# A change to a kernel

A Trainium2 kernel in Tile. Each change is traced through the code before it is run; then its result is given, and at the end why.

## The inputs

From the reference program:

~~~python
D_MODEL = 1024
BATCH = 1
SEQ = 256
DEPTH = 2
PLE_DIM = 256
HEAD_DIM = 64
DIFF_HEADS = 4
DIFF_QK = 2 * HEAD_DIM
DIFF_V = 2 * HEAD_DIM
FOX_HEADS = 4
FOX_DIM = HEAD_DIM
RET_HEADS = 4
RET_DIM = HEAD_DIM
WA = DIFF_HEADS * DIFF_V
WB = FOX_HEADS * FOX_DIM
WC = RET_HEADS * RET_DIM
MIX_WIDTH = WA + WB + WC
IN_SIZES = (DIFF_HEADS * DIFF_QK, DIFF_HEADS * DIFF_QK, WA, WB, WB, WB, FOX_HEADS, WC, WC, WC, WC)
IN_COLS = sum(IN_SIZES)
Q_BLOCK = 128
RET_CHUNK = 128
RET_THETA = 10000.0
D_FF_DENSE = 2816
N_EXPERTS = 8
TOP_K = 2
D_FF_EXPERT = 3584
N_DENSE = (DEPTH + 1) // 2
N_MOE = DEPTH // 2
EPS = 1e-6
NEG_INF = -1e30
kernel_name = "hymba_diff_fox_retnet_moe_trunk"
_drawn_inputs = setup_inputs
def setup_inputs(seed: int = 0) -> dict:
    key = jax.random.key(seed)
    ks = jax.random.split(key, 26)
    f32 = jnp.float32
    def nrm(k, shape, scale):
        return jax.random.normal(k, shape, f32) * scale
    def gain(k, shape):
        return 1.0 + 0.05 * jax.random.normal(k, shape, f32)
    return {
        "x": nrm(ks[0], (BATCH, SEQ, D_MODEL), 1.0),
        "p": nrm(ks[1], (DEPTH, BATCH, SEQ, PLE_DIM), 1.0),
        "norm_mix": gain(ks[2], (DEPTH, D_MODEL)),
        "w_in": nrm(ks[3], (DEPTH, D_MODEL, IN_COLS), D_MODEL ** -0.5),
        "b_forget": 3.0 + 0.5 * jax.random.normal(ks[4], (DEPTH, FOX_HEADS), f32),
        "lambda_q1": nrm(ks[5], (DEPTH, HEAD_DIM), 0.1),
        "lambda_k1": nrm(ks[6], (DEPTH, HEAD_DIM), 0.1),
        "lambda_q2": nrm(ks[7], (DEPTH, HEAD_DIM), 0.1),
        "lambda_k2": nrm(ks[8], (DEPTH, HEAD_DIM), 0.1),
        "diff_subln": gain(ks[9], (DEPTH, DIFF_V)),
        "ret_gn": gain(ks[10], (DEPTH, WC)),
        "w_out": nrm(ks[11], (DEPTH, MIX_WIDTH, D_MODEL), MIX_WIDTH ** -0.5),
        "norm_ffn": gain(ks[12], (DEPTH, D_MODEL)),
        "dense_w_gate": nrm(ks[13], (N_DENSE, D_MODEL, D_FF_DENSE), D_MODEL ** -0.5),
        "dense_w_up": nrm(ks[14], (N_DENSE, D_MODEL, D_FF_DENSE), D_MODEL ** -0.5),
        "dense_w_down": nrm(ks[15], (N_DENSE, D_FF_DENSE, D_MODEL), D_FF_DENSE ** -0.5),
        "router": nrm(ks[16], (N_MOE, D_MODEL, N_EXPERTS), D_MODEL ** -0.5),
        "moe_w_gate": nrm(ks[17], (N_MOE, N_EXPERTS, D_MODEL, D_FF_EXPERT), D_MODEL ** -0.5),
        "moe_w_up": nrm(ks[18], (N_MOE, N_EXPERTS, D_MODEL, D_FF_EXPERT), D_MODEL ** -0.5),
        "moe_w_down": nrm(ks[19], (N_MOE, N_EXPERTS, D_FF_EXPERT, D_MODEL), D_FF_EXPERT ** -0.5),
        "ple_norm": gain(ks[20], (DEPTH, D_MODEL)),
        "ple_gate": nrm(ks[21], (DEPTH, D_MODEL, D_MODEL), D_MODEL ** -0.5),
        "ple_proj": nrm(ks[22], (DEPTH, PLE_DIM, D_MODEL), PLE_DIM ** -0.5),
        "final_norm": gain(ks[23], (D_MODEL,)),
    }
def setup_inputs(seed=0):
    import zlib
    import numpy as np
    out = dict(_drawn_inputs(seed))
    spreads = {}
    factors = {'ple_norm': 4.411}
    for name, (base, spread) in spreads.items():
        noise = np.random.default_rng([zlib.crc32(name.encode()), seed]).standard_normal(out[name].shape)
        drawn = base * np.exp(spread * noise) if base else spread * noise
        out[name] = __import__('jax').numpy.asarray(drawn.astype(out[name].dtype))
    for name, factor in factors.items():
        out[name] = (out[name] * factor).astype(out[name].dtype)
    return out
~~~

## The kernel

This version passes the check below. Parts that the changes do not touch are left out, as marked.

~~~python
import math
from contextlib import ExitStack
import numpy as np
import concourse.bass as bass
import concourse.tile as tile
from concourse import mybir
from concourse.bass import ds
from concourse._compat import with_exitstack
FT = mybir.dt.float32
FR = mybir.dt.float32r
I32 = mybir.dt.int32
AF = mybir.ActivationFunctionType
OP = mybir.AluOpType
PSUM = bass.MemoryType.PSUM
D = 1024
S = 256
NT = 2
KD = D // 128
DEPTH = 2
PLE = 256
FD = 2816
FE = 3584
NE = 8
CAP = 128
EPS = 1e-6
NEG = -1e30
QA, KA, VA, QB, KB, VB, FB, QC, KC, VC, GC, END = 0, 512, 1024, 1536, 1792, 2048, 2304, 2308, 2564, 2820, 3076, 3332
_WIDTHS = [("ident", 128), ("mask", 384), ("tri", 128), ("cos", 256), ("sin", 256), ("decay", 4 * 256),
           ("slots", 128), ("below", 64), ("crow", 3), ("experts", 8)]
_AT = {}
# ... lines 31 to 34 left out
NCONST = _n
WMAX = 8 * 260
def _constants():
    c = np.zeros((128, NCONST), np.float32)
    def put(name, a):
        lo, hi = _AT[name]
        c[:, lo:hi] = np.asarray(a, np.float64).reshape(128, hi - lo)
# ... lines 42 to 53 left out
        for w, sc in ((0, 1.0), (1, 0.125)):
# ... lines 55 to 76 left out
def hymba_trunk(ctx: ExitStack, tc: tile.TileContext, A: dict, out: bass.AP, stop=None, cap=CAP, dump=None):
    nc = tc.nc
    V, G, ACT, PE = nc.vector, nc.gpsimd, nc.scalar, nc.tensor
    pool = lambda name, bufs=1, **k: ctx.enter_context(tc.tile_pool(name=name, bufs=bufs, **k))
    scoped = lambda name, bufs=1, side="left": tc.tile_pool(name=name, bufs=bufs, side=side, reuse_waits="tile")
    cp = pool("consts")
    small = pool("small", 4)
    psum = pool("psum", 4, space=PSUM)
    gp = pool("gains", 1)
    def mmtile():
        return psum.tile([128, 512], FT, name="mm", tag="mm")
    def aux():
        return psum.tile([128, 512], FT, name="aux", tag="aux")
    h = cp.tile([128, NT, D], FT, name="h")
    ident = cp.tile([128, 128], FT, name="ident")
    mhalf = cp.tile([128, 8], FT, name="mhalf")
    G.memset(mhalf, -0.5)
    ones = cp.tile([128, 128], FT, name="ones")
    G.memset(ones, 1.0)
    C = {}
    def load(t, src):
        nc.sync.dma_start(t, src)
        return t
    def const(name, p):
        lo, hi = _AT[name]
        C[name] = load(p.tile([128, hi - lo], FT, name="c_" + name), A["consts"][:, lo:hi])
        return C[name]
    def bcast(row, n, p, name, **k):
        return load(p.tile([128, n], FT, name=name, **k),
                    bass.AP(tensor=row.tensor, offset=row.offset, ap=[[0, 128], [1, n]]))
    load(h[:, 0], A["x"][0, :128, :])
    gain_0 = bcast(A["norm_mix"][0], D, gp, "gain")
    load(ident, A["consts"][:, _AT["ident"][0]:_AT["ident"][1]])
    load(h[:, 1], A["x"][0, 128:, :])
    work = pool("work", 1)
    class Ring:
        def __init__(self, p, raw, parts):
            self.p, self.raw, self.parts = p, raw, parts
            self.more, self.n = None, 0
        def widen(self, p, raw):
            self.more, self.extra, self.n = p, raw, 0
        def unit(self, src, nk, n):
            p, bufs = self.p, self.raw
            if self.more is not None:
                at, all_ = self.n % (self.raw + self.extra), self.raw + self.extra
                if (at + 1) * self.extra // all_ > at * self.extra // all_:
                    p, bufs = self.more, self.extra
                self.n += 1
            r = p.tile([128, WMAX], FT, name="raw", tag="raw", bufs=bufs)
            v = r[:, :nk * n].rearrange("p (k n) -> p k n", k=nk)
            load(v, src.rearrange("(k p) n -> p k n", p=128))
            hi = self.p.tile([128, WMAX], FR, name="whi", tag="whi", bufs=self.parts)
            lo = self.p.tile([128, WMAX], FR, name="wlo", tag="wlo", bufs=self.parts)
            hv = hi[:, :nk * n].rearrange("p (k n) -> p k n", k=nk)
            lv = lo[:, :nk * n].rearrange("p (k n) -> p k n", k=nk)
            for k in (slice(0, nk // 2), slice(nk // 2, nk)):
                ACT.copy(hv[:, k], v[:, k])
                V.tensor_tensor(lv[:, k], v[:, k], hv[:, k].bitcast(FT), op=OP.subtract)
            return hv, lv
    def mm(o, a, b, start, stop):
        PE.matmul(o, a, b, start=start, stop=stop, skip_group_check=True)
    def tok_mm(o, x, ks, unit, n0, n, t, start, stop):
        xh, xl = x
        wh, wl = unit
        r = slice(t * 128, (t + 1) * 128)
        for j, k in enumerate(ks):
            mm(o, xh[:, k, r], wh[:, j, n0:n0 + n], start and j == 0, False)
            mm(o, xl[:, k, r], wh[:, j, n0:n0 + n], False, False)
        for j, k in enumerate(ks):
            mm(o, xh[:, k, r], wl[:, j, n0:n0 + n], False, stop and j == len(ks) - 1)
    def col_mm(o, x, ks, unit, c0, start, stop):
        xh, xl = x
        wh, wl = unit
        c = slice(c0, c0 + 128)
        for j, k in enumerate(ks):
            mm(o, wh[:, j, c], xh[:, k, :], start and j == 0, False)
            mm(o, wh[:, j, c], xl[:, k, :], False, False)
        for j, k in enumerate(ks):
            mm(o, wl[:, j, c], xh[:, k, :], False, stop and j == len(ks) - 1)
    def split(hi, lo, src):
        ACT.copy(hi, src)
        V.tensor_tensor(lo, src, hi.bitcast(FT), op=OP.subtract)
    def rsqrt_mean(ss, n, scale=1.0):
        v = small.tile([128, 8], FT, name="rs_v")
        r = small.tile([128, 8], FT, name="rs_r")
        G.tensor_scalar(v[:, :n], ss, scale, EPS, op0=OP.mult, op1=OP.add)
        G.tensor_tensor(r[:, :n], v[:, :n], mhalf[:, :n], op=OP.pow)
        return r
    HALF = (slice(0, 512), slice(512, 1024))
    sums = {}
    def squares(t, n):
        if t not in sums:
            sums[t] = small.tile([128, 2], FT, name="rms_ss")
        sq = work.tile([128, 512], FT, name="sq")
        ACT.activation(sq, h[:, t, HALF[n]], AF.Square, accum_out=sums[t][:, n:n + 1])
    def add_h(t, n, a):
        V.tensor_tensor(h[:, t, HALF[n]], h[:, t, HALF[n]], a, op=OP.add)
        squares(t, n)
    def rms_rows(t, g, o, done=None):
        ss = sums.pop(t)
        tot = small.tile([128, 1], FT, name="rms_tot")
        G.tensor_tensor(tot, ss[:, 0:1], ss[:, 1:2], op=OP.add)
        r = rsqrt_mean(tot, 1, 1.0 / D)
        for n in range(2):
            V.scalar_tensor_tensor(o[:, HALF[n]], h[:, t, HALF[n]], r[:, :1], g[:, HALF[n]], op0=OP.mult, op1=OP.mult)
            if done:
                done(n)
    def turn(src, x, t, k0=0, n=4):
        ps = aux()
        for j in range(n):
            PE.transpose(ps[:, j * 128:(j + 1) * 128], src[:, j * 128:(j + 1) * 128], ident)
        v = ps[:, :n * 128].rearrange("p (k n) -> p k n", k=n)
        r = slice(t * 128, (t + 1) * 128)
        split(x[0][:, k0:k0 + n, r], x[1][:, k0:k0 + n, r], v)
    def gain(row):
        return bcast(row, D, gp, "gain")
    def new_x(p):
        xh = p.tile([128, KD, S], FR, name="xh", tag="xh")
        xl = p.tile([128, KD, S], FR, name="xl", tag="xl")
        return xh, xl
    def norm_turned(p, xnp, g):
        x = new_x(p)
        for t in range(NT):
            xn = xnp.tile([128, D], FT, name="xn", tag="xn")
            rms_rows(t, g, xn, lambda n: turn(xn[:, HALF[n]], x, t, 4 * n))
        return x
    for t in range(NT):
        for n in range(2):
            squares(t, n)
    def mixer(i, ring, xp, xnp, mp, wk):
        win = A["w_in"][i]
        g = gain_0 if i == 0 else gain(A["norm_mix"][i])
        x = norm_turned(xp, xnp, g)
        lam_init = 0.8 - 0.6 * math.exp(-0.3 * i)
        K = {}
        def tok_chunks(*chunks):
            work = []
            for c0, n, evict in chunks:
                if n > 260:
                    us = [(ring.unit(win[kk * 512:(kk + 1) * 512, c0:c0 + n], 4, n), range(4 * kk, 4 * kk + 4))
                          for kk in range(2)]
                else:
                    us = [(ring.unit(win[:, c0:c0 + n], 8, n), range(8))]
                work.append((n, evict, us))
                constants(c0)
            for t in range(NT):
                for n, evict, us in work:
                    ps = mmtile()
                    for j, (u, ks) in enumerate(us):
                        tok_mm(ps[:, :n], x, ks, u, 0, n, t, j == 0, j == len(us) - 1)
                    evict(t, ps)
        def constants(c0):
            if c0 == VB:
                if i == 0:
                    const("tri", cp)
                K["crow"] = const("crow", mp)
                K["cos"], K["sin"] = const("cos", mp), const("sin", mp)
            elif c0 == QC:
                K["mask"] = const("mask", mp)
                K["decay"] = const("decay", mp)
            elif c0 == VC:
                K["rgn"] = bcast(A["ret_gn"][i], 256, mp, "rgn")
                diff_lambda()
        def col_half(c0, o, half):
            u = ring.unit(win[:, c0 + half * 256:c0 + half * 256 + 256], 8, 256)
            for j in range(2):
                ps = mmtile()
                col_mm(ps[:, :S], x, range(8), u, j * 128, True, True)
                ACT.copy(o[:, 2 * half + j], ps[:, :S])
        otok = [xnp.tile([128, D], FT, name="xn", tag="xn") for t in range(NT)]
        def softmax_head(q, k, s, extra=None):
# ... lines 248 to 252 left out
            nz = wk.tile([128, 384], FT, name="nz")
            nm = small.tile([128, 2], FT, name="nm")
# ... lines 255 to 257 left out
            e = wk.tile([128, 384], FT, name="e", bufs=6)
# ... lines 259 to 262 left out
        def turn_w(w):
            ps = aux()
            for j in range(3):
                PE.transpose(ps[:, j * 128:(j + 1) * 128], w[:, j * 128:(j + 1) * 128], ident)
            wt = wk.tile([128, 384], FT, name="wt")
            ACT.copy(wt, ps[:, :384])
            return wt
        def av(o, wt, v, c0, n):
            c = slice(c0, c0 + n)
            mm(o[:, 0], wt[:, :128], v[:, 0, c], True, True)
            mm(o[:, 1], wt[:, 128:256], v[:, 0, c], True, False)
            mm(o[:, 1], wt[:, 256:], v[:, 1, c], False, True)
        va = mp.tile([128, NT, 512], FT, name="va")
        qa = mp.tile([128, 4, S], FT, name="qa")
        ka = mp.tile([128, 4, S], FT, name="ka")
        def diff_lambda():
            lq = mp.tile([128, 4, 64], FT, name="lq")
# ... lines 280 to 284 left out
            ls = small.tile([128, 2], FT, name="ls")
            le = small.tile([128, 2], FT, name="le")
            nlam = mp.tile([128, 1], FT, name="nlam")
            lj = wk.tile([128, 64], FT, name="lj", bufs=1)
# ... lines 289 to 294 left out
        def diff_scores(p):
            s = small.tile([128, 4], FT, name="ds")
# ... lines 297 to 308 left out
        def diff_out(p):
# ... lines 310 to 313 left out
            ss = small.tile([128, 2], FT, name="dss")
            for t in range(NT):
                sq = wk.tile([128, 128], FT, name="sq", bufs=1)
# ... lines 317 to 321 left out
        vb = mp.tile([128, NT, 256], FT, name="vb")
        fb = mp.tile([128, NT, 4], FT, name="fb")
        qkb = mp.tile([128, 4, S], FT, name="qkb")
        def vb_evict(t, ps):
            ACT.copy(vb[:, t], ps[:, :256])
            V.tensor_tensor(fb[:, t], ps[:, 256:260], bf, op=OP.add)
        def fox_rows():
            fz = small.tile([128, NT, 4], FT, name="fz", bufs=1)
            fe = small.tile([128, NT, 4], FT, name="fe", bufs=1)
# ... lines 331 to 336 left out
            sp = wk.tile([128, 2, NT, 4, 32], FT, name="rot_a", bufs=1)
# ... lines 338 to 342 left out
            for z in range(2):
# ... lines 344 to 349 left out
                rh = wk.tile([128, S], FR, name="row_h", bufs=1)
                row = mp.tile([128, S], FR, name=f"row{z}")
                ACT.copy(rh, ps[:, :S])
                rt = wk.tile([128, S], FT, name="row_t", bufs=1)
# ... lines 354 to 356 left out
        def fox_scores(hd):
            r = slice(64 * (hd % 2), 64 * (hd % 2) + 64)
            rr = slice(32 * hd, 32 * hd + 4)
            s = small.tile([128, 2], FT, name="fs", bufs=4)
            e = softmax_head(qkb[r, hd // 2], qkb[r, 2 + hd // 2], s, (K["row", 0][rr], K["row", 1][rr]))
            V.reciprocal(s, s)
            K["e", hd] = e, s
        def fox_out(hd):
            e, s = K.pop(("e", hd))
            wt = turn_w(e)
            ps = aux()
            o = ps[:, :128].rearrange("p (t n) -> p t n", t=NT)
            av(o, wt, vb, hd * 64, 64)
            for t in range(NT):
                V.tensor_scalar(otok[t][:, 512 + hd * 64:576 + hd * 64], o[:, t], s[:, t:t + 1], None, op0=OP.mult)
        qkc = mp.tile([128, 4, S], FT, name="qkc")
        vc = mp.tile([128, NT, 256], FT, name="vc")
        gc = mp.tile([128, NT, 256], FT, name="gc")
        oc = mp.tile([128, NT * 4, 64], FT, name="oc")
        def rotate(t, ps):
# ... lines 377 to 379 left out
            a = wk.tile([128, 2, 4, 64], FT, name="rot_a", bufs=1)
            b = wk.tile([128, 2, 4, 64], FT, name="rot_b", bufs=1)
# ... lines 382 to 393 left out
        def ret_scores(hd):
            dec = K["decay"].rearrange("p (h n) -> p h n", h=4)
            r = slice(64 * (hd % 2), 64 * (hd % 2) + 64)
            q, k = qkc[r, hd // 2], qkc[r, 2 + hd // 2]
            ps = aux()
            mm(ps[:, :256], k[:, :128], q, True, True)
            mm(ps[:, 256:384], k[:, 128:], q[:, 128:], True, True)
            at = wk.tile([128, 384], FT, name="at", bufs=4)
            V.tensor_tensor(at[:, :256], ps[:, :256], dec[:, hd], op=OP.mult)
            V.tensor_tensor(at[:, 256:], ps[:, 256:384], dec[:, hd, :128], op=OP.mult)
            K["at", hd] = at
        def ret_out():
# ... lines 406 to 410 left out
            mu = small.tile([128, 8], FT, name="mu", bufs=1)
# ... lines 412 to 414 left out
            sq = wk.tile([128, 2, 4, 64], FT, name="rot_b", bufs=1).rearrange("p w h d -> p (w h) d")
            ACT.activation(sq, oc, AF.Square)
            va8 = small.tile([128, 8], FT, name="va8", bufs=1)
# ... lines 418 to 423 left out
        def gc_evict(t, ps):
            ACT.activation(gc[:, t], ps[:, :256], AF.Silu)
# ... lines 426 to 458 left out
        for t in range(NT):
            V.tensor_tensor(otok[t][:, 768:], oc[:, 4 * t:4 * t + 4].rearrange("p g n -> p (g n)"), gc[:, t],
                            op=OP.mult)
        wout = A["w_out"][i]
        y = [[mmtile() for n in range(2)] for t in range(NT)]
        ox = new_x(xp)
        ks_ = (4, 6, 0, 2)
        for k in ks_:
            u = ring.unit(wout[k * 128:(k + 2) * 128, :], 2, D)
            for t in range(NT):
                turn(otok[t][:, k * 128:(k + 2) * 128], ox, t, k, 2)
                for n in range(2):
                    tok_mm(y[t][n], ox, range(k, k + 2), u, n * 512, 512, t, k == ks_[0], k == ks_[-1])
                    if k == ks_[-1]:
                        add_h(t, n, y[t][n])
    def ple_rows(i, ring, pp, wk):
        pt = wk.tile([128, NT, PLE], FT, name="ptok", bufs=1)
        for t in range(NT):
            load(pt[:, t], A["p"][i, 0, t * 128:(t + 1) * 128, :])
        px = (wk.tile([128, 2, S], FR, name="pxh", bufs=1), wk.tile([128, 2, S], FR, name="pxl", bufs=1))
        for t in range(NT):
            turn(pt[:, t], px, t, 0, 2)
        u = ring.unit(A["ple_proj"][i], 2, D)
        for t in range(NT):
            for n in range(2):
                ps = mmtile()
                tok_mm(ps, px, range(2), u, n * 512, 512, t, True, True)
                ACT.copy(pp[:, t, n * 512:(n + 1) * 512], ps)
    def ple(i, ring, xp, xnp, pp, wk):
        g = gain(A["ple_norm"][i])
        x = norm_turned(xp, xnp, g)
        w = A["ple_gate"][i]
        for n in range(2):
            us = [ring.unit(w[kk * 512:(kk + 1) * 512, n * 512:(n + 1) * 512], 4, 512) for kk in range(2)]
            for t in range(NT):
                ps = mmtile()
                for kk in range(2):
                    tok_mm(ps, x, range(4 * kk, 4 * kk + 4), us[kk], 0, 512, t, kk == 0, kk == 1)
                c = slice(n * 512, (n + 1) * 512)
                sg = wk.tile([128, 512], FT, name="ple_sg")
                ACT.activation(sg, ps, AF.Sigmoid)
                V.tensor_tensor(sg, sg, pp[:, t, c], op=OP.mult)
                add_h(t, n, sg)
    def dense(ring, xp, xnp, fp, between):
        g = gain(A["norm_ffn"][0])
        x = norm_turned(xp, xnp, g)
        wg, wu, wd = A["dense_w_gate"][0], A["dense_w_up"][0], A["dense_w_down"][0]
        y = [[aux() for n in range(2)] for t in range(NT)]
        NF = FD // 256
        prev = None
        def down(f, hx):
            u = ring.unit(wd[f * 256:(f + 1) * 256, :], 2, D)
            for t in range(NT):
                for n in range(2):
                    tok_mm(y[t][n], hx, range(2), u, n * 512, 512, t, f == 0, f == NF - 1)
                    if f == NF - 1:
                        add_h(t, n, y[t][n])
        for f in range(NF):
# ... lines 517 to 519 left out
            hx = (fp.tile([128, 2, S], FR, name="hh"), fp.tile([128, 2, S], FR, name="hl"))
            if f == 0:
                for t in range(NT):
                    for z in range(2):
                        tok_mm(ps[t][:, z * 256:(z + 1) * 256], x, range(8), us[z], 0, 256, t, True, True)
            else:
                for z in range(2):
                    for j in range(2):
                        col_mm(ps[j][:, z * 256:(z + 1) * 256], x, range(8), us[z], j * 128, True, True)
            for j in range(2):
                sg = fp.tile([128, S], FT, name="sg")
                ACT.activation(sg, ps[j][:, :256], AF.Silu)
                V.tensor_tensor(sg, sg, ps[j][:, 256:], op=OP.mult)
                if f == 0:
                    turn(sg, hx, j, 0, 2)
                else:
                    split(hx[0][:, j], hx[1][:, j], sg)
            if f > 0:
                down(f - 1, prev)
            prev = hx
        down(NF - 1, prev)
        between()
    def moe(ring, ep, between):
        g = gain(A["norm_ffn"][1])
        xrow = ep.tile([128, NT, D], FT, name="xrow", bufs=1)
        rt = ep.tile([128, KD, NE], FT, name="router", bufs=1)
        load(rt, A["router"][0].rearrange("(k p) e -> p k e", p=128))
        slots = const("slots", ep)
        below = const("below", ep).rearrange("p (e j) -> p e j", e=NE)
        lg = ep.tile([128, NT, NE], FT, name="lg", bufs=1)
        rank = ep.tile([128, NT, NE], FT, name="rank", bufs=1)
        sel = ep.tile([128, NT, NE], FT, name="sel", bufs=1)
        gate = ep.tile([128, NT, NE], FT, name="gate", bufs=1)
        slot = ep.tile([128, NT, NE], FT, name="slot", bufs=1)
        s1 = ep.tile([128, 4], FT, name="s1", bufs=1)
        for t in range(NT):
            xn = xrow[:, t]
            xt = ep.tile([128, KD, 128], FT, name="xt_e", tag=("yxh", "yxl")[t], bufs=1)
            def turned(n):
                ps = aux()
                for j in range(4):
                    PE.transpose(ps[:, j * 128:(j + 1) * 128], xn[:, (4 * n + j) * 128:(4 * n + j + 1) * 128], ident)
                ACT.copy(xt[:, 4 * n:4 * n + 4], ps.rearrange("p (k n) -> p k n", k=4))
            rms_rows(t, g, xn, turned)
            ps = aux()
            for k in range(KD):
                mm(ps[:, :NE], xt[:, k], rt[:, k], k == 0, k == KD - 1)
            l = lg[:, t]
            V.tensor_copy(l, ps[:, :NE])
            cmp = ep.tile([128, 2, NE, NE], FT, name="cmp", bufs=2)
            lj = l[:, None, :].to_broadcast([128, NE, NE])
            li = l[:, :, None].to_broadcast([128, NE, NE])
            V.tensor_tensor(cmp[:, 0], lj, li, op=OP.is_gt)
            V.tensor_tensor(cmp[:, 1], lj, li, op=OP.is_equal)
            V.tensor_tensor(cmp[:, 1], cmp[:, 1], below, op=OP.mult)
            V.tensor_tensor(cmp[:, 0], cmp[:, 0], cmp[:, 1], op=OP.add)
            V.tensor_reduce(rank[:, t], cmp[:, 0], axis=mybir.AxisListType.X, op=OP.add)
            V.tensor_scalar(sel[:, t], rank[:, t], 2.0, None, op0=OP.is_lt)
            V.tensor_reduce(s1[:, t:t + 1], l, axis=mybir.AxisListType.X, op=OP.max, negate=True)
            ex = ep.tile([128, NE], FT, name="ex", bufs=2)
            ACT.activation(ex, l, AF.Exp, bias=s1[:, t:t + 1])
            V.scalar_tensor_tensor(ex, ex, 1.0, sel[:, t], op0=OP.mult, op1=OP.mult, accum_out=s1[:, 2 + t:3 + t])
            V.reciprocal(s1[:, 2 + t:3 + t], s1[:, 2 + t:3 + t])
            V.tensor_scalar(gate[:, t], ex, s1[:, 2 + t:3 + t], None, op0=OP.mult)
        between()
        ps = aux()
        tri = C["tri"]
        mm(ps[:, :NE], tri, sel[:, 0], True, True)
        mm(ps[:, NE:2 * NE], ones[:, :128], sel[:, 0], True, False)
        mm(ps[:, NE:2 * NE], tri, sel[:, 1], False, True)
        mm(ps[:, 2 * NE:3 * NE], ones[:, :128], sel[:, 0], True, False)
        mm(ps[:, 2 * NE:3 * NE], ones[:, :128], sel[:, 1], False, True)
        for t in range(NT):
            V.tensor_tensor(slot[:, t], sel[:, t], ps[:, t * NE:(t + 1) * NE], op=OP.mult)
        V.tensor_scalar(slot, slot, -1.0, None, op0=OP.add)
        cmax = ep.tile([128, 1], FT, name="cmax", bufs=1)
        cmax_i = ep.tile([1, 1], I32, name="cmax_i", bufs=1)
        V.tensor_reduce(cmax, ps[:, 2 * NE:3 * NE], axis=mybir.AxisListType.X, op=OP.max)
        V.tensor_copy(cmax_i, cmax[0:1])
        wg, wu, wd = A["moe_w_gate"][0], A["moe_w_up"][0], A["moe_w_down"][0]
        NF = FE // 512
        def rows(w, e, r0, n, c):
            if isinstance(e, int):
                return w[e, r0:r0 + n, c]
            return w[ds(e, 1), r0:r0 + n, c].rearrange("o r c -> (o r) c")
        def prepare(col, n):
            pe = ep.tile([128, NT, 128], FT, name="pe")
            for t in range(NT):
                if n < 128:
                    V.memset(pe[:, t, n:], 0.0)
                V.tensor_scalar(pe[:, t, :n], slots[:, :n], col(t), None, op0=OP.is_equal)
            xg = (ep.tile([128, KD, 128], FR, name="xgh"), ep.tile([128, KD, 128], FR, name="xgl"))
            for k0 in (0, 4):
                ps = aux()
                for j in range(4):
                    k = k0 + j
                    for t in range(NT):
                        mm(ps[:, j * 128:(j + 1) * 128], xrow[:, t, k * 128:(k + 1) * 128], pe[:, t],
                           t == 0, t == NT - 1)
                split(xg[0][:, k0:k0 + 4], xg[1][:, k0:k0 + 4], ps.rearrange("p (k n) -> p k n", k=4))
            ps = aux()
            for t in range(NT):
                PE.transpose(ps[:, t * 128:(t + 1) * 128], pe[:, t], ident)
            pt = ep.tile([128, NT, 128], FR, name="pt")
            ACT.copy(pt, ps[:, :256].rearrange("p (t n) -> p t n", t=NT))
            return xg, pt
        def gate_up(e, f, xg):
            c = slice(f * 512, (f + 1) * 512)
            ps = []
            for w in (wg, wu):
                p1 = mmtile()
                for kk in range(2):
                    u = ring.unit(rows(w, e, kk * 512, 512, c), 4, 512)
                    tok_mm(p1, xg, range(4 * kk, 4 * kk + 4), u, 0, 512, 0, kk == 0, kk == 1)
                ps.append(p1)
            sg = ep.tile([128, 512], FT, name="sg")
            ACT.activation(sg, ps[0], AF.Silu)
            V.tensor_tensor(sg, sg, ps[1], op=OP.mult)
            return sg
        def down(e, f, sg, y):
            hx = (ep.tile([128, 4, 128], FR, name="hxh"), ep.tile([128, 4, 128], FR, name="hxl"))
            turn(sg, hx, 0, 0)
            for kk in range(2):
                u = ring.unit(rows(wd, e, f * 512 + kk * 256, 256, slice(0, D)), 2, D)
                for n in range(2):
                    tok_mm(y[n], (hx[0][:, 2 * kk:2 * kk + 2], hx[1][:, 2 * kk:2 * kk + 2]), range(2), u, n * 512,
                           512, 0, f == 0 and kk == 0, f == NF - 1 and kk == 1)
        def scatter(y, pt, gcol):
            yx = (ep.tile([128, D], FR, name="yxh", tag="yxh", bufs=1), ep.tile([128, D], FR, name="yxl", tag="yxl", bufs=1))
            for n in range(2):
                c = slice(n * 512, (n + 1) * 512)
                split(yx[0][:, c], yx[1][:, c], y[n])
            for t in range(NT):
                for n in range(2):
                    c = slice(n * 512, (n + 1) * 512)
                    ps = aux()
                    for z in range(2):
                        mm(ps, pt[:, t], yx[z][:, c], z == 0, z == 1)
                    V.scalar_tensor_tensor(h[:, t, c], ps, gcol(t), h[:, t, c], op0=OP.mult, op1=OP.add)
        class Job:
            def __init__(self, e, col, n, gcol):
                self.e, self.col, self.n, self.gcol = e, col, n, gcol
                self.y = None
            def prepare(self):
                self.xg, self.pt = prepare(self.col, self.n)
            def down(self, f, sg):
                if f == 0:
                    self.y = [aux() for n in range(2)]
                down(self.e, f, sg, self.y)
                if f == NF - 1:
                    scatter(self.y, self.pt, self.gcol)
        def run(jobs):
            jobs[0].prepare()
            pend = None
            for n, job in enumerate(jobs):
                for f in range(NF):
                    sg = gate_up(job.e, f, job.xg)
                    if pend is not None:
                        pend[0].down(*pend[1:])
                    pend = (job, f, sg)
                    if f == NF - 3 and n + 1 < len(jobs):
                        jobs[n + 1].prepare()
            pend[0].down(*pend[1:])
        run([Job(e, lambda t, e=e: slot[:, t, e:e + 1], cap, lambda t, e=e: gate[:, t, e:e + 1]) for e in range(NE)])
        experts = const("experts", ep)
        ei = ep.tile([128, 1], FT, name="ei", bufs=1)
        hot = ep.tile([128, NE], FT, name="hot", bufs=1)
        se = ep.tile([128, NT, 2], FT, name="se", bufs=1)
        V.memset(ei, 0.0)
        n_max = nc.values_load(cmax_i[0:1, 0:1], min_val=0, max_val=S)
        with tc.If(n_max > cap):
            with tc.For_i(0, NE, 1) as e:
                V.tensor_scalar(hot, experts, ei, None, op0=OP.is_equal)
                V.tensor_scalar(ei, ei, 1.0, None, op0=OP.add)
                for t in range(NT):
                    for z, src in ((0, slot), (1, gate)):
                        hj = ep.tile([128, NE], FT, name="hj", bufs=2)
                        V.scalar_tensor_tensor(hj, hot, 1.0, src[:, t], op0=OP.mult, op1=OP.mult,
                                               accum_out=se[:, t, z:z + 1])
                for s0 in range(cap, S, 128):
                    sc = ep.tile([128, NT], FT, name="sc", bufs=2)
                    V.tensor_scalar(sc, se[:, :, 0], float(-s0), None, op0=OP.add)
                    run([Job(e, lambda t: sc[:, t:t + 1], min(128, S - s0), lambda t: se[:, t, 1:2])])
    def store():
        for t in range(NT):
            nc.sync.dma_start(out[0, t * 128:(t + 1) * 128, :], h[:, t])
    ring = Ring(pool("ring"), 4, 3)
    with scoped("xt", 2, "right") as xp, scoped("xn", 2, "right") as xnp:
        for i in range(DEPTH):
            with scoped(f"mix{i}") as mp, scoped(f"mixw{i}", 2) as wk:
                mixer(i, ring, xp, xnp, mp, wk)
            if stop == f"mix{i}":
                return store()
            if i == 0:
                with scoped("ffn", 2) as fp, scoped("ple0") as pl:
                    pp = pl.tile([128, NT, D], FT, name="pp")
                    dense(ring, xp, xnp, fp, lambda: ple_rows(0, ring, pp, fp))
                    if stop == "ffn0":
                        return store()
                    ple(0, ring, xp, xnp, pp, fp)
                    if stop == "ple0":
                        return store()
    with scoped("ringB") as rp, scoped("ple1") as pl:
        ring.widen(rp, 5)
        pp = pl.tile([128, NT, D], FT, name="pp")
        with scoped("moe", 2, "right") as ep:
            moe(ring, ep, lambda: ple_rows(1, ring, pp, ep))
        if stop == "moe":
            return store()
        with scoped("xt1", 1, "right") as xp, scoped("xn1", 2, "right") as xnp:
            for t in range(NT):
                for n in range(2):
                    squares(t, n)
            ple(1, ring, xp, xnp, pp, xnp)
            g = gain(A["final_norm"])
            for t in range(NT):
                o = xnp.tile([128, D], FT, name="xn", tag="xn")
                rms_rows(t, g, o, lambda n: nc.sync.dma_start(out[0, t * 128:(t + 1) * 128, HALF[n]], o[:, HALF[n]]))
_INS = ['x', 'p', 'norm_mix', 'w_in', 'b_forget', 'lambda_q1', 'lambda_k1', 'lambda_q2', 'lambda_k2', 'diff_subln',
        'ret_gn', 'w_out', 'norm_ffn', 'dense_w_gate', 'dense_w_up', 'dense_w_down', 'router', 'moe_w_gate',
        'moe_w_up', 'moe_w_down', 'ple_norm', 'ple_gate', 'ple_proj', 'final_norm']
_OUTS = [((1, S, D), 'float32')]
def kernel(**inputs):
    import concourse.bacc as _bacc
    from concourse.bass_utils import run_bass_kernel_spmd as _run
    nc = _bacc.Bacc("TRN2", target_bir_lowering=False, num_devices=1)
    arrays, aps = {}, {}
    for name in _INS + ["consts"]:
        a = _constants() if name == "consts" else np.ascontiguousarray(inputs[name])
        arrays[f"in_{name}_dram"] = a
        aps[name] = nc.dram_tensor(f"in_{name}_dram", a.shape, mybir.dt.from_np(a.dtype), kind="ExternalInput").ap()
    shape, dtype = _OUTS[0]
    o = nc.dram_tensor("out_0_dram", shape, mybir.dt.from_np(np.dtype(dtype)), kind="ExternalOutput").ap()
# ... lines 753 to 757 left out
~~~

## The check

Each version is built for the chip and then run in the instruction-level simulator with its race detector on. The run must end, and the outputs must be finite and agree with the reference within bounds. A version can fail by a data race, a semaphore race, a deadlock, NaN or inf, wrong values, a read of memory that it has not written, or a refusal by the build. The simulator fills memory that was never written with NaN and refuses most reads of bytes that still belong to an earlier tile. Tile gives a tile its slot at its first write; tiles of one tag take their slots in the order in which the code first writes them, while other ready work may be reordered; a deadlock over slots is found when the kernel is built.

## Change 1, to the kernel above

~~~diff
--- before.py
+++ after.py
@@ -104,10 +104,17 @@
     def bcast(row, n, p, name, **k):
         return load(p.tile([128, n], FT, name=name, **k),
                     bass.AP(tensor=row.tensor, offset=row.offset, ap=[[0, 128], [1, n]]))
-    load(h[:, 0], A["x"][0, :128, :])
-    gain_0 = bcast(A["norm_mix"][0], D, gp, "gain")
+    HALF = (slice(0, 512), slice(512, 1024))
+    def load_x(t):
+        for n in range(2):
+            load(h[:, t, HALF[n]], A["x"][0, t * 128:(t + 1) * 128, HALF[n]])
+    g_row = gp.tile([128, D], FT, name="gain")
+    load(g_row[0:1], A["norm_mix"][0:1])
+    load_x(0)
     load(ident, A["consts"][:, _AT["ident"][0]:_AT["ident"][1]])
-    load(h[:, 1], A["x"][0, 128:, :])
+    gain_0 = [aux() for n in range(2)]
+    for n in range(2):
+        PE.matmul(gain_0[n], ones[0:1], g_row[0:1, HALF[n]], start=True, stop=True)
     work = pool("work", 1)
     class Ring:
         def __init__(self, p, raw, parts):
@@ -115,7 +122,7 @@
             self.more, self.n = None, 0
         def widen(self, p, raw):
             self.more, self.extra, self.n = p, raw, 0
-        def unit(self, src, nk, n):
+        def fetch(self, src, nk, n, pieces=1):
             p, bufs = self.p, self.raw
             if self.more is not None:
                 at, all_ = self.n % (self.raw + self.extra), self.raw + self.extra
@@ -124,7 +131,13 @@
                 self.n += 1
             r = p.tile([128, WMAX], FT, name="raw", tag="raw", bufs=bufs)
             v = r[:, :nk * n].rearrange("p (k n) -> p k n", k=nk)
-            load(v, src.rearrange("(k p) n -> p k n", p=128))
+            w = src.rearrange("(k p) n -> p k n", p=128)
+            for j in range(pieces):
+                k = slice(j * nk // pieces, (j + 1) * nk // pieces)
+                load(v[:, k], w[:, k])
+            return v, nk, n
+        def unit(self, src, nk, n):
+            v, nk, n = self.fetch(src, nk, n) if not isinstance(src, tuple) else src
             hi = self.p.tile([128, WMAX], FR, name="whi", tag="whi", bufs=self.parts)
             lo = self.p.tile([128, WMAX], FR, name="wlo", tag="wlo", bufs=self.parts)
             hv = hi[:, :nk * n].rearrange("p (k n) -> p k n", k=nk)
@@ -162,7 +175,6 @@
         G.tensor_scalar(v[:, :n], ss, scale, EPS, op0=OP.mult, op1=OP.add)
         G.tensor_tensor(r[:, :n], v[:, :n], mhalf[:, :n], op=OP.pow)
         return r
-    HALF = (slice(0, 512), slice(512, 1024))
     sums = {}
     def squares(t, n):
         if t not in sums:
@@ -178,9 +190,11 @@
         G.tensor_tensor(tot, ss[:, 0:1], ss[:, 1:2], op=OP.add)
         r = rsqrt_mean(tot, 1, 1.0 / D)
         for n in range(2):
-            V.scalar_tensor_tensor(o[:, HALF[n]], h[:, t, HALF[n]], r[:, :1], g[:, HALF[n]], op0=OP.mult, op1=OP.mult)
+            gn = g[n] if isinstance(g, list) else g[:, HALF[n]]
+            V.scalar_tensor_tensor(o[:, HALF[n]], h[:, t, HALF[n]], r[:, :1], gn, op0=OP.mult, op1=OP.mult)
             if done:
                 done(n)
+        return r
     def turn(src, x, t, k0=0, n=4):
         ps = aux()
         for j in range(n):
@@ -200,10 +214,7 @@
             xn = xnp.tile([128, D], FT, name="xn", tag="xn")
             rms_rows(t, g, xn, lambda n: turn(xn[:, HALF[n]], x, t, 4 * n))
         return x
-    for t in range(NT):
-        for n in range(2):
-            squares(t, n)
-    def mixer(i, ring, xp, xnp, mp, wk):
+    def mixer(i, ring, xp, xnp, mp, wk, first=None, after=None):
         win = A["w_in"][i]
         g = gain_0 if i == 0 else gain(A["norm_mix"][i])
         x = norm_turned(xp, xnp, g)
@@ -216,7 +227,8 @@
                     us = [(ring.unit(win[kk * 512:(kk + 1) * 512, c0:c0 + n], 4, n), range(4 * kk, 4 * kk + 4))
                           for kk in range(2)]
                 else:
-                    us = [(ring.unit(win[:, c0:c0 + n], 8, n), range(8))]
+                    src = first if first is not None and c0 == VB else win[:, c0:c0 + n]
+                    us = [(ring.unit(src, 8, n), range(8))]
                 work.append((n, evict, us))
                 constants(c0)
             for t in range(NT):
@@ -471,6 +483,8 @@
                     tok_mm(y[t][n], ox, range(k, k + 2), u, n * 512, 512, t, k == ks_[0], k == ks_[-1])
                     if k == ks_[-1]:
                         add_h(t, n, y[t][n])
+                        if after:
+                            after(t, n)
     def ple_rows(i, ring, pp, wk):
         pt = wk.tile([128, NT, PLE], FT, name="ptok", bufs=1)
         for t in range(NT):
@@ -540,10 +554,8 @@
         down(NF - 1, prev)
         between()
     def moe(ring, ep, between):
-        g = gain(A["norm_ffn"][1])
+        g = gain_1
         xrow = ep.tile([128, NT, D], FT, name="xrow", bufs=1)
-        rt = ep.tile([128, KD, NE], FT, name="router", bufs=1)
-        load(rt, A["router"][0].rearrange("(k p) e -> p k e", p=128))
         slots = const("slots", ep)
         below = const("below", ep).rearrange("p (e j) -> p e j", e=NE)
         lg = ep.tile([128, NT, NE], FT, name="lg", bufs=1)
@@ -553,19 +565,12 @@
         slot = ep.tile([128, NT, NE], FT, name="slot", bufs=1)
         s1 = ep.tile([128, 4], FT, name="s1", bufs=1)
         for t in range(NT):
-            xn = xrow[:, t]
-            xt = ep.tile([128, KD, 128], FT, name="xt_e", tag=("yxh", "yxl")[t], bufs=1)
-            def turned(n):
-                ps = aux()
-                for j in range(4):
-                    PE.transpose(ps[:, j * 128:(j + 1) * 128], xn[:, (4 * n + j) * 128:(4 * n + j + 1) * 128], ident)
-                ACT.copy(xt[:, 4 * n:4 * n + 4], ps.rearrange("p (k n) -> p k n", k=4))
-            rms_rows(t, g, xn, turned)
             ps = aux()
             for k in range(KD):
-                mm(ps[:, :NE], xt[:, k], rt[:, k], k == 0, k == KD - 1)
+                mm(ps[:, :NE], hT[:, k, t * 128:(t + 1) * 128], rg[:, k], k == 0, k == KD - 1)
+            r = rms_rows(t, g, xrow[:, t])
             l = lg[:, t]
-            V.tensor_copy(l, ps[:, :NE])
+            V.tensor_scalar(l, ps[:, :NE], r[:, :1], None, op0=OP.mult)
             cmp = ep.tile([128, 2, NE, NE], FT, name="cmp", bufs=2)
             lj = l[:, None, :].to_broadcast([128, NE, NE])
             li = l[:, :, None].to_broadcast([128, NE, NE])
@@ -581,7 +586,6 @@
             V.scalar_tensor_tensor(ex, ex, 1.0, sel[:, t], op0=OP.mult, op1=OP.mult, accum_out=s1[:, 2 + t:3 + t])
             V.reciprocal(s1[:, 2 + t:3 + t], s1[:, 2 + t:3 + t])
             V.tensor_scalar(gate[:, t], ex, s1[:, 2 + t:3 + t], None, op0=OP.mult)
-        between()
         ps = aux()
         tri = C["tri"]
         mm(ps[:, :NE], tri, sel[:, 0], True, True)
@@ -639,12 +643,13 @@
         def down(e, f, sg, y):
             hx = (ep.tile([128, 4, 128], FR, name="hxh"), ep.tile([128, 4, 128], FR, name="hxl"))
             turn(sg, hx, 0, 0)
-            for kk in range(2):
-                u = ring.unit(rows(wd, e, f * 512 + kk * 256, 256, slice(0, D)), 2, D)
-                for n in range(2):
-                    tok_mm(y[n], (hx[0][:, 2 * kk:2 * kk + 2], hx[1][:, 2 * kk:2 * kk + 2]), range(2), u, n * 512,
-                           512, 0, f == 0 and kk == 0, f == NF - 1 and kk == 1)
-        def scatter(y, pt, gcol):
+            us = [None, None]
+            for kk, n in ((0, 0), (0, 1), (1, 0), (1, 1)) if f < NF - 1 else ((0, 0), (1, 0), (0, 1), (1, 1)):
+                if us[kk] is None:
+                    us[kk] = ring.unit(rows(wd, e, f * 512 + kk * 256, 256, slice(0, D)), 2, D)
+                tok_mm(y[n], (hx[0][:, 2 * kk:2 * kk + 2], hx[1][:, 2 * kk:2 * kk + 2]), range(2), us[kk], n * 512,
+                       512, 0, f == 0 and kk == 0, f == NF - 1 and kk == 1)
+        def scatter(y, pt, gcol, last):
             yx = (ep.tile([128, D], FR, name="yxh", tag="yxh", bufs=1), ep.tile([128, D], FR, name="yxl", tag="yxl", bufs=1))
             for n in range(2):
                 c = slice(n * 512, (n + 1) * 512)
@@ -656,9 +661,12 @@
                     for z in range(2):
                         mm(ps, pt[:, t], yx[z][:, c], z == 0, z == 1)
                     V.scalar_tensor_tensor(h[:, t, c], ps, gcol(t), h[:, t, c], op0=OP.mult, op1=OP.add)
+                    if last:
+                        squares(t, n)
+        between()
         class Job:
-            def __init__(self, e, col, n, gcol):
-                self.e, self.col, self.n, self.gcol = e, col, n, gcol
+            def __init__(self, e, col, n, gcol, last=False):
+                self.e, self.col, self.n, self.gcol, self.last = e, col, n, gcol, last
                 self.y = None
             def prepare(self):
                 self.xg, self.pt = prepare(self.col, self.n)
@@ -667,8 +675,8 @@
                     self.y = [aux() for n in range(2)]
                 down(self.e, f, sg, self.y)
                 if f == NF - 1:
-                    scatter(self.y, self.pt, self.gcol)
-        def run(jobs):
+                    scatter(self.y, self.pt, self.gcol, self.last)
+        def run(jobs, at=None, overflow=None):
             jobs[0].prepare()
             pend = None
             for n, job in enumerate(jobs):
@@ -677,37 +685,68 @@
                     if pend is not None:
                         pend[0].down(*pend[1:])
                     pend = (job, f, sg)
+                    if f == 0 and n == at:
+                        overflow()
                     if f == NF - 3 and n + 1 < len(jobs):
                         jobs[n + 1].prepare()
             pend[0].down(*pend[1:])
-        run([Job(e, lambda t, e=e: slot[:, t, e:e + 1], cap, lambda t, e=e: gate[:, t, e:e + 1]) for e in range(NE)])
         experts = const("experts", ep)
         ei = ep.tile([128, 1], FT, name="ei", bufs=1)
         hot = ep.tile([128, NE], FT, name="hot", bufs=1)
         se = ep.tile([128, NT, 2], FT, name="se", bufs=1)
-        V.memset(ei, 0.0)
-        n_max = nc.values_load(cmax_i[0:1, 0:1], min_val=0, max_val=S)
-        with tc.If(n_max > cap):
-            with tc.For_i(0, NE, 1) as e:
-                V.tensor_scalar(hot, experts, ei, None, op0=OP.is_equal)
-                V.tensor_scalar(ei, ei, 1.0, None, op0=OP.add)
-                for t in range(NT):
-                    for z, src in ((0, slot), (1, gate)):
-                        hj = ep.tile([128, NE], FT, name="hj", bufs=2)
-                        V.scalar_tensor_tensor(hj, hot, 1.0, src[:, t], op0=OP.mult, op1=OP.mult,
-                                               accum_out=se[:, t, z:z + 1])
-                for s0 in range(cap, S, 128):
-                    sc = ep.tile([128, NT], FT, name="sc", bufs=2)
-                    V.tensor_scalar(sc, se[:, :, 0], float(-s0), None, op0=OP.add)
-                    run([Job(e, lambda t: sc[:, t:t + 1], min(128, S - s0), lambda t: se[:, t, 1:2])])
+        def overflow():
+            V.memset(ei, 0.0)
+            n_max = nc.values_load(cmax_i[0:1, 0:1], min_val=0, max_val=S)
+            with tc.If(n_max > cap):
+                with tc.For_i(0, NE, 1) as e:
+                    V.tensor_scalar(hot, experts, ei, None, op0=OP.is_equal)
+                    V.tensor_scalar(ei, ei, 1.0, None, op0=OP.add)
+                    for t in range(NT):
+                        for z, src in ((0, slot), (1, gate)):
+                            hj = ep.tile([128, NE], FT, name="hj", bufs=2)
+                            V.scalar_tensor_tensor(hj, hot, 1.0, src[:, t], op0=OP.mult, op1=OP.mult,
+                                                   accum_out=se[:, t, z:z + 1])
+                    for s0 in range(cap, S, 128):
+                        sc = ep.tile([128, NT], FT, name="sc", bufs=2)
+                        V.tensor_scalar(sc, se[:, :, 0], float(-s0), None, op0=OP.add)
+                        run([Job(e, lambda t: sc[:, t:t + 1], min(128, S - s0), lambda t: se[:, t, 1:2])])
+        run([Job(e, lambda t, e=e: slot[:, t, e:e + 1], cap, lambda t, e=e: gate[:, t, e:e + 1], e == NE - 1)
+             for e in range(NE)], NE // 2, overflow)
     def store():
         for t in range(NT):
             nc.sync.dma_start(out[0, t * 128:(t + 1) * 128, :], h[:, t])
     ring = Ring(pool("ring"), 4, 3)
+    first = ring.fetch(A["w_in"][0][:, VB:VB + 260], 8, 260, 2)
+    load_x(1)
+    for t in range(NT):
+        for n in range(2):
+            squares(t, n)
+    hT = rg = gain_1 = None
+    def scaled_router():
+        g = gain(A["norm_ffn"][1])
+        rt = load(cp.tile([128, KD, NE], FT, name="router"), A["router"][0].rearrange("(k p) e -> p k e", p=128))
+        ps = aux()
+        for k in range(KD):
+            PE.matmul(ps[:, k:k + 1], g[0:1, k * 128:(k + 1) * 128], ones[0:1, 0:1], start=True, stop=True,
+                      skip_group_check=True)
+        V.tensor_tensor(rt, rt, ps[:, :KD, None].to_broadcast([128, KD, NE]), op=OP.mult)
+        return g, rt
+    def turn_h(t, n):
+        ps = aux()
+        for j in range(4):
+            k = 4 * n + j
+            PE.transpose(ps[:, j * 128:(j + 1) * 128], h[:, t, k * 128:(k + 1) * 128], ident)
+        ACT.copy(hT[:, 4 * n:4 * n + 4, t * 128:(t + 1) * 128], ps.rearrange("p (k n) -> p k n", k=4))
     with scoped("xt", 2, "right") as xp, scoped("xn", 2, "right") as xnp:
         for i in range(DEPTH):
             with scoped(f"mix{i}") as mp, scoped(f"mixw{i}", 2) as wk:
-                mixer(i, ring, xp, xnp, mp, wk)
+                def after(t, n):
+                    nonlocal hT, rg, gain_1
+                    if hT is None:
+                        hT = xp.tile([128, KD, S], FT, name="hT", tag="xh")
+                        gain_1, rg = scaled_router()
+                    turn_h(t, n)
+                mixer(i, ring, xp, xnp, mp, wk, first if i == 0 else None, after if i == DEPTH - 1 else None)
             if stop == f"mix{i}":
                 return store()
             if i == 0:
@@ -727,9 +766,6 @@
         if stop == "moe":
             return store()
         with scoped("xt1", 1, "right") as xp, scoped("xn1", 2, "right") as xnp:
-            for t in range(NT):
-                for n in range(2):
-                    squares(t, n)
             ple(1, ring, xp, xnp, pp, xnp)
             g = gain(A["final_norm"])
             for t in range(NT):
~~~

### Trace

1. The diff, hunk by hunk.
- Head: x arrives as halves of `h`. `g_row` (pool `gains`) receives one row, and two `aux` banks hold its broadcast from a K=1 matmul.
- `Ring.fetch` is split out of `unit`; a tuple source skips the load.
- `rms_rows` accepts a list gain and returns `r`.
- `mixer` gains `first` and `after`.
- `moe`: logits come from `hT`, `rg` and `r`. The `router` and `xt_e` tiles are gone from `ep`, and `between()` moves down.
- `down` visits (kk, n) in another order at the last f; `scatter` may call `squares`.
- `overflow` moves to expert 4, f=0.
- Tail: `first`, `load_x(1)`, squares, `scaled_router`, `turn_h`, `after`; the old squares before `ple(1)` go.

2. Gain broadcast. `PE.matmul(gain_0[n], ones[0:1], g_row[0:1, HALF[n]], ...)` has K=1, M=128, N=512. Each output is 2048 bytes, exactly one bank. `ones` is memset above it, and only partition 0 of `g_row` is read, the one the DMA writes. In `scalar_tensor_tensor` the PSUM operand is only `gn`; `h` is SBUF and `r` is a scalar. The Trainium skill's PSUM page warns that a second PSUM tensor input reads as zeros; here there is one.

3. Do the held banks choke `aux` (4 slots)? Gains hold 2. Turns for t=0 take the other 2. At t=1, n=0, the last read of `gain_0[0]` precedes the third turn in code; at n=1, `gain_0[1]` is read before the fourth. Even strict rotation finds each bank readable and then free. Closed.

4. `first`: raw is 8*260 = 2080 = `WMAX`. The pieces are k 0..3 and 4..7, which cover all of `v`. In `tok_chunks` the branch is taken when `c0 == VB`. The chunk list lies in omitted lines, but `vb_evict` reads `ps[:, 256:260]`, so this chunk is 260 wide and takes the 8-block path. One of four raw slots is occupied early; if other chunks come first, three remain for them. Each half's cast reads `v` after its own load by Tile's dependency tracking.

5. `scaled_router`. For k=0, 3, 7 the matmul takes `g[0:1, k*128:(k+1)*128]` as stationary and one element of `ones`, giving column k with `ps[p,k] = g[k*128+p]`. Each `start=True` clears the bank's written bits but not its data, and each column has a single matmul, so no partial sum is lost. `rt[p,k,e]` is `router[k*128+p,e]`, so the product is diag(g) W. The logits then become r times the sum of h g W, equal to the old formula up to rounding. `rt` is in `cp`, which lives throughout and grows by 256 bytes; `ep` loses the same.

6. `gains` has one buffer. `gain_1` is first written after the mixer-1 gain's last read in `norm_turned`, then is read by the column matmuls and both moe `rms_rows`, all ahead of the gain for `ple(1)`. The waits go forward only.

7. `hT` contents. Calls come as (t,n) = (0,0), (0,1), (1,0), (1,1), each after `add_h(t, n, ...)`. Each `turn_h` fills k=4n..4n+3 at columns t*128 onward; four calls fill all 8x256. The bytes are 8192, matching `xh`. Of two `xh` slots, `ox` holds one and mixer 1's `x` has finished its reads, so `hT` gets a slot.

8. `hT` lifetime. It belongs to pool `xt`, whose `with` closes before `moe`; yet `mm(ps[:, :NE], hT[:, k, t * 128:(t + 1) * 128], rg[:, k], ...)` reads it there. Can `ep` tiles cover it first? Tile's per-tile release depends on all accessors, and the pools are declared `reuse_waits="tile"`, so a covering tile should wait for these reads.

9. Could that waiting form a cycle? The logit matmuls need `hT`, `rg` and two `aux` banks, nothing from `ep`. Both t=0 and t=1 can finish with no `ep` tile written. A wait by `slots`, `xrow` or `lg` on `hT` therefore clears.

10. A weaker reading of the release, ending it at the scope's close, needs the placement. `xt` is outermost on the right, 32 KiB, with `xh` plausibly in its first half. `ep` is roughly 58 KiB, so that half would face its middle: `xgh`, `xgl`, `pt`, `sg`. Those are written from `pe`, hence from `slot`, hence from both sets of logits, so data dependencies order them after the reads. The placement is an estimate, and the Trainium skill does not say whether a tile may be named after its pool's scope; this stays the main risk.

11. Moe sums. `rms_rows` pops the sums the mixer's `add_h` made. The last expert's `scatter` calls `squares(t, n)` after each update of `h`, both halves of both t. `ple(1)` pops them. The overflow jobs have `last=False` and run at expert 4, so every change to `h` precedes the final squares. `hT` and `xrow` are not recomputed from the changed `h`.

12. `down` at f=6: visits (0,0), (1,0), (0,1), (1,1). Each y[n] still sees kk=0 then kk=1, with stop on kk=1. At f=0 the start is on kk=0. Two units are live against three `whi`/`wlo` slots.

13. Overflow position. At n=4, f=0: `gate_up` of job 4 is done, then job 3's f=6 down and scatter, then `overflow()`. Held across the If: job 4's `xg`, `pt` and one `sg`. Job 4's `y` does not yet exist. Inner `prepare` needs one `xgh`, `xgl`, `pt`: two slots each, enough.

14. Does `sg` deadlock? Two slots, one held outside. The inner f=1 `sg` is allocated in code before `down(f=0)` reads the inner f=0 `sg`. The write of the f=1 tile must wait for those transposes. They depend only on the f=0 `sg`, `ident` and an `aux` bank, none on the f=1 `sg`, so ready work goes ahead and frees the slot. The units of f=1 only feed two `mm` banks out of four. It closes, at a loss of overlap.

15. `between()` now follows the slot computation and `cmax`; it uses `ep` tags of its own and `pp`, which only `ple(1)` reads. `cmax_i` is written long before `values_load`. Names close too: `hT`, `rg` and `gain_1` are assigned in the trunk scope and set through `nonlocal` before `moe` is called.

16. Forecast. No certain fault emerged. The riskiest access is the read of `hT` in `moe` after `xt` closes, closed by the per-tile release over all accessors and by logit matmuls that need nothing from `ep`. Next is the `sg` pressure in the overflow loop, closed by the independence of the f=0 transposes. The version is expected to pass, with a build refusal or stale read of `hT` as the residual.

Verdict before the run: it passes the check (chance of passing: 66 in 100).

### Result

The version deadlocked.

~~~text
DeadlockException: Deadlock detected!
Tile gain_14351 (needed by I-14352, InstDMACopy from kernel.py::98) is waiting for a slot of tag 'gain' (without tag= or offset=, a tile's tag is its name) of pool 'gains' (bufs=1); all of that tag's slots are held by gain_14143.
Tile sg_9387 (needed by I-9248, BassTileConditionalBlock from kernel.py::700) is waiting for a slot of tag 'sg' (without tag= or offset=, a tile's tag is its name) of pool 'moe' (bufs=2); only 1 of that tag's slots is held (by sg_9159), but this control-flow block can't start until as many are free as its body uses.
If the tiles on a line above must be live at the same time, raise bufs= for their tag or give some of them another tag.
  line 789, in kernel: with tile.TileContext(nc) as tc:
~~~

## Trying a fix

The second line is the root: the conditional block I-9248 needs sg_9387, while one of the two `sg` slots of pool `moe` is held by sg_9159. At `n == at`, `f == 0`, `gate_up` has made expert 4's `sg`, and `pend = (job, f, sg)` keeps it for a `down` that comes after `overflow()`. The body's seven `sg` tiles use both slots, and a block starts only when both are free; its inner transposes cannot help. The call under `if f == 0 and n == at:` set this off. The `gain` line follows: `ple(1)` and its gain wait behind the block. A repair can enter the If with no `sg` pending. Flushing after `gate_up` would leave expert 4's two `y` banks open in `aux`, so the flush belongs before it.

~~~diff
--- before.py
+++ after.py
@@ -681,4 +681,8 @@
             pend = None
             for n, job in enumerate(jobs):
+                if n == at:
+                    pend[0].down(*pend[1:])
+                    pend = None
+                    overflow()
                 for f in range(NF):
                     sg = gate_up(job.e, f, job.xg)
@@ -686,6 +690,4 @@
                         pend[0].down(*pend[1:])
                     pend = (job, f, sg)
-                    if f == 0 and n == at:
-                        overflow()
                     if f == NF - 3 and n + 1 < len(jobs):
                         jobs[n + 1].prepare()
~~~

Expert 3's last `down` and `scatter` now come before the If, freeing both `sg` slots, its `y` banks and `yxh`/`yxl`. Expert 4 holds only one `xgh`, `xgl` and `pt` of two, and the body makes one of each. With `at` None the inner run never enters the branch. No space is added. The remaining risk is a fault hidden by the deadlock, chiefly the read of `hT` after pool `xt` closes, or the new rounding of the logits. Chance of passing: 83 in 100.

The patched version passed the check.

The pass confirms that entering the If with no `sg` pending cures the fault; it was not run on a chip. Expert 3's last `down` and `scatter` already stood before the If in change 1; what leaves the second `sg` slot free is that expert 4's first `gate_up` now comes after the If. Given up is the code order that placed that `down` after that `gate_up`; the order inside the block stays. A separate tag for the block's `sg`, at a cost in SBUF, is an untested other place. "`ple(1)` and its gain wait" is inexact: that gain likely holds the slot, and the final norm's waits.

## Why change 1 failed

The rule that decides is the message's: a control-flow block starts only when as many slots of a tag are free as its body uses for its own tiles. Here the reader of the held `sg`, the transposes of expert 4's first `down`, stands after the block and writes an `aux` tile; the block's own `aux` tiles come first in that tag's order, so that reader could not go ahead and free the slot. Before the change `overflow`'s code stood after the whole first `run`, whose final `pend[0].down(*pend[1:])` had consumed the last pending `sg`.

On a chip. The build stops while the instructions are being ordered, so no program exists and nothing reaches a chip.

The trace in hindsight. Step 14 reached the right tile and the right count, "Two slots, one held outside", and then closed it wrongly: "none on the f=1 `sg`, so ready work goes ahead and frees the slot". It assumed that the block could start with only one `sg` slot free. Tile schedules everything within an `If` as one unit. The slot count, the inner `gate_up` before `down`, and `pend` held across `overflow()` were all printed. The question left unasked was whether the reader of the tile held outside comes before the block.

Step 13's reckoning for `xgh`, `xgl` and `pt` holds: one held outside, one used inside. Step 16 ranked `hT` above `sg` and repeated the false closure of step 14, "closed by the independence of the f=0 transposes", so its forecast of a pass was wrong. The patched version leaves the `hT` read after the `xt` scope as it was, and it passed, so that was no fault for this check.

To carry over. When a control-flow block is placed where tiles are still held, as in the middle of a software pipeline, count for each tag the tiles held across it whose readers come after it, add the slots that the block's body uses for its own tiles, and compare with `bufs`. Reordering within the block cannot be relied on to free a slot that the block needs before it starts.
